# A change to a kernel

A Trainium2 kernel in Tile. Each change is traced through the code before it is run; then its result is given, and at the end why.

## The inputs

From the reference program:

~~~python
D_MODEL = 1024
BATCH = 1
SEQ = 512
DEPTH = 1
DEC_BATCH = 8
DEC_SEQ = 4
PAST_LEN = 2048
PAGE_SIZE = 128
D_MIX = D_MODEL
D_ATTN = D_MIX // 2
D_GMLP = D_MIX - D_ATTN
HEAD_DIM = 64
N_HEADS = D_ATTN // HEAD_DIM
N_KV = 2
GQA = N_HEADS // N_KV
WINDOW = 128
ROPE_THETA = 10000.0
CHUNK = 128
G_DIM = 64
G_HEADS = D_GMLP // G_DIM
D_FF = 2816
EPS = 1e-6
Q_W = N_HEADS * HEAD_DIM
KV_W = N_KV * HEAD_DIM
D_IN = Q_W + 2 * KV_W + 2 * D_GMLP
kernel_name = "hymba_swa_sink_gmlp_macaron_step"
_first_inputs = setup_inputs
_narrow_inputs = setup_inputs
~~~

The reference program's inputs, by name, type and shape:

~~~text
x_prompt: float32 [1, 512, 1024]
x_sample: float32 [8, 4, 1024]
cache_k_win: float32 [1, 8, 128, 2, 64]
cache_v_win: float32 [1, 8, 128, 2, 64]
norm_ffn1: float32 [1, 1024]
ffn1_gate: float32 [1, 1024, 2816]
ffn1_up: float32 [1, 1024, 2816]
ffn1_down: float32 [1, 2816, 1024]
norm_mix: float32 [1, 1024]
w_in: float32 [1, 1024, 1792]
attn_sinks: float32 [1, 8]
gmlp_v_norm: float32 [1, 512]
gmlp_w_s: float32 [1, 8, 128, 128]
gmlp_b_s: float32 [1, 8, 128]
norm_attn_out: float32 [1, 512]
norm_gmlp_out: float32 [1, 512]
w_out: float32 [1, 1024, 1024]
norm_ffn2: float32 [1, 1024]
ffn2_gate: float32 [1, 1024, 2816]
ffn2_up: float32 [1, 1024, 2816]
ffn2_down: float32 [1, 2816, 1024]
norm_final: float32 [1024]
~~~

## The kernel

This version passes the check below.

~~~python
import numpy as np
import concourse.bass as bass
import concourse.tile as tile
from concourse import mybir
F32 = mybir.dt.float32
F32R = mybir.dt.float32r
AF = mybir.ActivationFunctionType
ALU = mybir.AluOpType
PSUM = bass.MemoryType.PSUM
D = 1024
ND = 8
DFF = 2816
NF = 22
NP = 512
NSMP = 32
NT = NP + NSMP
HT = NT // 2
EPS = 1e-6
CHUNKS = [(0, 6), (6, 6), (12, 6), (18, 4)]
P_MM = 113.4
RAW_BUFS = 5
W_BUFS = 5
class Prog:
    def __init__(self, tc, a):
        self.tc = tc
        self.nc = tc.nc
        self.a = a
        self.side = []
        self.credit = 0.0
        self.n3 = 0
        self.deferred = []
    def tick(self, ns):
        self.credit += ns
        while self.side and self.credit >= self.side[0][1]:
            self.credit = 0.0
            self._advance()
    def _advance(self):
        g = self.side[0][0]
        try:
            self.side[0][1] = next(g)
        except StopIteration:
            self.side.pop(0)
    def drain(self):
        while self.side:
            self._advance()
        self.credit = 0.0
    def add_side(self, gen, first=0.0):
        if not self.side:
            self.credit = 0.0
        self.side.append([gen, first])
    def defer(self, holder, fn):
        self.deferred.append(fn)
        self.flush(holder, 2)
    def flush(self, holder, keep=0):
        while self.deferred and ("R" in holder or len(self.deferred) > keep):
            if "R" not in holder:
                self.drain()
            self.deferred.pop(0)()
    def stream(self, units):
        self.units = units
        self.pieces = []
        for ui, (ap, nk) in enumerate(units):
            for c in range(2):
                self.pieces.append((ui, c, nk))
        self.raw = {}
        self.w = {}
        self.next_load = 0
        self.next_hi = 0
        self.next_lo = 0
    def load_one(self, parts=1):
        i = self.next_load
        if i >= len(self.pieces):
            return
        self.next_load += 1
        ui, c, nk = self.pieces[i]
        t = self.p_raw.tile([128, 1024], F32, tag="raw", name=f"raw{i}")
        w = nk * 128 // parts
        for j in range(parts):
            self.nc.sync.dma_start(out=t[:, j * w:(j + 1) * w], in_=self.units[ui][0][:, c, j * w:(j + 1) * w])
        self.raw[i] = t
    def conv_hi(self, parts=1):
        i = self.next_hi
        if i >= len(self.pieces):
            return
        self.next_hi += 1
        w = self.pieces[i][2] * 128 // parts
        h = self.p_w.tile([128, 1024], F32R, tag="wh", name=f"wh{i}")
        for j in range(parts):
            self.nc.scalar.activation(h[:, j * w:(j + 1) * w], self.raw[i][:, j * w:(j + 1) * w], AF.Copy)
        self.w[i] = [h, None]
    def conv_lo(self, parts=1):
        i = self.next_lo
        if i >= len(self.pieces):
            return
        self.next_lo += 1
        w = self.pieces[i][2] * 128 // parts
        l = self.p_w.tile([128, 1024], F32R, tag="wl", name=f"wl{i}")
        for j in range(parts):
            s = slice(j * w, (j + 1) * w)
            self.nc.vector.tensor_tensor(l[:, s], self.raw[i][:, s], self.w[i][0][:, s], op=ALU.subtract)
        self.w[i][1] = l
        del self.raw[i]
        self.load_one()
    def conv_step(self):
        self.conv_lo()
        self.conv_hi()
    def gemm_T(self, acc, piece, off, rhs_h, rhs_l, order, gs=(0, 1)):
        mm = self.nc.tensor.matmul
        wh, wl = self.w[piece]
        n = len(order)
        for i, k in enumerate(order):
            ws = slice((off + k) * 128, (off + k) * 128 + 128)
            first, last = i == 0, i == n - 1
            h, l = rhs_h(k), rhs_l(k)
            for g in gs:
                mm(acc[:, g, :HT], wh[:, ws], h[:, g * HT:(g + 1) * HT], start=first, stop=False)
            for g in gs:
                mm(acc[:, g, :HT], wh[:, ws], l[:, g * HT:(g + 1) * HT], start=False, stop=False)
            for g in gs:
                mm(acc[:, g, :HT], wl[:, ws], h[:, g * HT:(g + 1) * HT], start=False, stop=last)
            self.tick(3 * len(gs) * P_MM)
    def acc(self, name, three=False):
        if three:
            self.n3 += 1
            if self.n3 % 3 == 0:
                return self.p_sp.tile([128, 2, 512], F32, tag="sp", name=name)
        return self.p_acc.tile([128, 2, 512], F32, tag="acc", name=name)
    @staticmethod
    def g2(ap):
        return ap.rearrange("p (g n) -> p g n", g=2)
    def rstat(self, ss, n, tag, holder):
        nc = self.nc
        pss = self.p_ms.tile([128, 8], F32, tag="tr", name=f"pss_{tag}")
        for s in range(5):
            t0 = min(s * 128, NT - 128)
            nc.tensor.matmul(pss[:, s:s + 1], ss[:, t0:t0 + 128], self.ones[:, 0:1], start=True, stop=True)
        nc.tensor.matmul(pss[0:32, 5:6], ss[:, NP:NT], self.ones[:, 0:1], start=True, stop=True)
        var = self.p_st.tile([128, 6], F32, tag="var", name=f"var_{tag}")
        rs = self.p_st.tile([128, 6], F32, tag="rs", name=f"rs_{tag}")
        nc.gpsimd.memset(var[:, 5:6], 1.0)
        nc.vector.tensor_scalar(var[:, 0:5], pss[:, 0:5], 1.0 / n, EPS, op0=ALU.mult, op1=ALU.add)
        nc.vector.tensor_scalar(var[0:32, 5:6], pss[0:32, 5:6], 1.0 / n, EPS, op0=ALU.mult, op1=ALU.add)
        nc.gpsimd.tensor_tensor(rs, var, self.mhalf, op=ALU.pow)
        dg = self.p_st.tile([128, 5, 128], F32, tag="sq", name=f"dg_{tag}")
        nc.vector.tensor_tensor(dg, self.ident[:, None, :].to_broadcast([128, 5, 128]),
                                rs[:, 0:5][:, :, None].to_broadcast([128, 5, 128]), op=ALU.mult)
        holder["rs"] = rs
        yield 3600.0
        b0 = self.p_ms.tile([128, 512], F32, tag="tr", name=f"rb0_{tag}")
        b1 = self.p_ms.tile([128, 512], F32, tag="po", name=f"rb1_{tag}")
        nc.tensor.matmul(b0, self.ones, dg[:, 0:4, :], start=True, stop=True)
        nc.tensor.matmul(b1[:, 0:128], self.ones, dg[:, 4, :], start=True, stop=True)
        R = self.p_st.tile([128, NT], F32, tag="R", name=f"R_{tag}")
        nc.scalar.copy(R[:, 0:NP], b0)
        nc.vector.tensor_copy(R[:, NP:NT], b1[:, 96:128])
        holder["R"] = R
    def sq_acc(self, x_ap, ss, first, tag):
        nc = self.nc
        if first:
            nc.scalar.activation(ss, x_ap, AF.Square)
            return
        n = x_ap.shape[-1]
        sq = self.p_st.tile([128, 5, 128], F32, tag="sq", name=f"sq_{tag}")
        sq = sq.rearrange("p a b -> p (a b)")[:, 0:n]
        nc.scalar.activation(sq, x_ap, AF.Square)
        nc.vector.tensor_tensor(ss, ss, sq, op=ALU.add)
    def split_gain(self, x_ap, gcol, hi, lo):
        nc = self.nc
        nc.vector.tensor_scalar(hi, x_ap, gcol, None, op0=ALU.mult)
        nc.vector.scalar_tensor_tensor(out=lo, in0=x_ap, scalar=gcol, in1=hi, op0=ALU.mult, op1=ALU.subtract)
    def down(self, tag, ci, f0, nf, pc, H, post, final):
        nc = self.nc
        last = ci == len(CHUNKS) - 1
        def add_half(ad, m, gs):
            lo, hi = gs[0] * HT, gs[-1] * HT + HT
            xm = self.x[:, m, lo:hi]
            v = (lambda t: self.g2(t)) if len(gs) == 2 else (lambda t: t)
            src = ad[:, :, :HT] if len(gs) == 2 else ad[:, gs[0], :HT]
            nc.vector.scalar_tensor_tensor(out=v(xm), in0=src, scalar=0.5, in1=v(xm), op0=ALU.mult, op1=ALU.add)
        groups = [(0,), (1,)] if last and final else [(0, 1)]
        for gs in groups:
            for m in range(ND):
                p, off = (pc + m, 0) if nf > 4 else (pc + m // 2, (m % 2) * nf)
                ad = self.acc(f"ad{tag}_{ci}_{m}_{gs[0]}", True)
                self.gemm_T(ad, p, off, lambda k: H[f0 + k][0], lambda k: H[f0 + k][1], range(nf), gs)
                add_half(ad, m, gs)
                if last:
                    if final:
                        final(m, gs[0])
                    else:
                        post(m)
                if nf > 4 or m % 2:
                    self.conv_step()
    def ffn(self, tag, piece0, holder, post, final=None):
        nc = self.nc
        tc = self.tc
        st = {}
        with tc.tile_pool(name=f"h_{tag}", bufs=1) as p_h, tc.tile_pool(name=f"f_{tag}", bufs=2) as p_f:
            H = {}
            pc = piece0
            for ci, (f0, nf) in enumerate(CHUNKS):
                for f in range(f0, f0 + nf):
                    ag = self.acc(f"ag{tag}_{f}", True)
                    self.gemm_T(ag, pc, 0, self.rh, self.rl, range(ND))
                    self.conv_step()
                    s = p_f.tile([128, NT], F32, tag="s", name=f"s{tag}_{f}")
                    def ev_gate(ag=ag, s=s):
                        nc.vector.tensor_tensor(self.g2(s), ag[:, :, :HT], self.g2(holder["R"]), op=ALU.mult)
                        nc.scalar.activation(s, s, AF.Silu)
                    self.defer(holder, ev_gate)
                    pc += 1
                    au = self.acc(f"au{tag}_{f}", True)
                    self.gemm_T(au, pc, 0, self.rh, self.rl, range(ND))
                    self.conv_step()
                    pc += 1
                    H[f] = (p_h.tile([128, NT], F32R, tag="hh", bufs=8, name=f"hh{tag}_{f}"),
                            p_h.tile([128, NT], F32R, tag="hl", bufs=8, name=f"hl{tag}_{f}"))
                    hp = p_f.tile([128, NT], F32, tag="hp", name=f"hp{tag}_{f}")
                    def ev_up(au=au, s=s, hp=hp, h=H[f]):
                        nc.vector.tensor_tensor(s, s, holder["R"], op=ALU.mult)
                        nc.vector.tensor_tensor(self.g2(hp), au[:, :, :HT], self.g2(s), op=ALU.mult)
                        nc.scalar.activation(h[0], hp, AF.Copy)
                        nc.vector.tensor_tensor(h[1], hp, h[0], op=ALU.subtract)
                    self.defer(holder, ev_up)
                self.flush(holder)
                self.down(tag, ci, f0, nf, pc, H, post, final)
                pc += ND if nf > 4 else ND // 2
        return pc
    def rh(self, k):
        return self.xh[:, self.xo[k], :]
    def rl(self, k):
        return self.xl[:, self.xo[k], :]
    def post_norm(self, gains, ss, tag):
        def f(m):
            self.split_gain(self.x[:, m, :], gains[:, m:m + 1], self.rh(m), self.rl(m))
            self.sq_acc(self.x[:, m, :], ss, m == 0, f"{tag}{m}")
        return f
    def mix(self, pc, hold):
        nc = self.nc
        tc = self.tc
        a = self.a
        mm = nc.tensor.matmul
        g2 = self.g2
        from contextlib import ExitStack
        scratch = ExitStack()
        with tc.tile_pool(name="mx", bufs=1) as pm, tc.tile_pool(name="mxr", bufs=2) as pr, scratch:
            pb = scratch.enter_context(tc.tile_pool(name="mxb", bufs=2))
            def big(name):
                return pb.tile([128, 2304], F32, tag="big", name=name)
            rC, rS, maskp, masks, sinkb = self.pre
            kcv = big("kcv")[:, 0:2048].rearrange("p (i b s) -> p i b s", i=2, b=8)
            nc.gpsimd.dma_start(out=kcv, in_=a["kcv"])
            kct, vc = kcv[:, 0], kcv[:, 1]
            qT = pm.tile([128, 4, NT], F32, name="qT")
            yT = qT
            qs = pm.tile([128, 8, 4, 4], F32, name="qs")
            kT = pm.tile([128, NT], F32, name="kT")
            vt = pm.tile([128, 4, 128], F32, name="vt")
            vs = pm.tile([32, 128], F32, name="vs")
            gv = pm.tile([128, 5, 512], F32, name="gv")
            u = pm.tile([128, 4, NT], F32, name="u")
            ssa = self.p_st.tile([128, NT], F32, tag="ss", bufs=1, name="ssa")
            def t544(name):
                return pr.tile([128, NT], F32, tag="t", bufs=5, name=name)
            S = {}
            def exps(so, mx, sink, nh, w, key):
                st = pr.tile([128, 5, 8], F32, tag="smst", bufs=2, name=f"st{key}")
                nm, es, sm, mm_, rd = (st[:, i, :nh] for i in range(5))
                nc.vector.tensor_tensor(mm_, mx, sink, op=ALU.max)
                nc.vector.tensor_scalar(nm, mm_, -1.0, None, op0=ALU.mult)
                nc.vector.tensor_tensor(es, sink, mm_, op=ALU.subtract)
                nc.scalar.activation(es, es, AF.Exp)
                for h in range(nh):
                    nc.scalar.activation(so[:, h, :w], so[:, h, :w], AF.Exp, bias=nm[:, h:h + 1],
                                         accum_out=sm[:, h:h + 1])
                return st
            def norms(so, st, nh, w):
                es, sm, rd = st[:, 1, :nh], st[:, 2, :nh], st[:, 4, :nh]
                nc.vector.tensor_tensor(sm, sm, es, op=ALU.add)
                nc.vector.reciprocal(rd, sm)
                for h in range(nh):
                    nc.vector.tensor_scalar(so[:, h, :w], so[:, h, :w], rd[:, h:h + 1], None, op0=ALU.mult)
            def scores(n, jp):
                q0 = n * 128
                k0 = max(0, q0 - 128)
                w = q0 + 128 - k0
                if jp == 0:
                    S[n] = (big(f"so{n}")[:, 0:2048].rearrange("p (h s) -> p h s", h=8),
                            pr.tile([128, 8], F32, tag="mx", name=f"mx{n}"), w)
                so, mx, w = S[n]
                sp = self.p_sp.tile([128, 2, 512], F32, tag="sp", name=f"sp{n}_{jp}")
                for g in range(2):
                    gs = slice(g * 64, g * 64 + 64)
                    for jj in range(2):
                        j = jp * 2 + jj
                        mm(sp[:, g, jj * 256:jj * 256 + w], qT[gs, j, q0:q0 + 128], kT[gs, k0:k0 + w],
                           start=True, stop=True)
                for g in range(2):
                    for jj in range(2):
                        h = g * 4 + jp * 2 + jj
                        nc.vector.tensor_tensor_reduce(so[:, h, :w], sp[:, g, jj * 256:jj * 256 + w],
                                                       maskp[:, 256 - w:256], scale=0.125, scalar=-3.0e38,
                                                       op0=ALU.add, op1=ALU.max, accum_out=mx[:, h:h + 1])
            def probs(n):
                so, mx, w = S[n]
                S["st", n] = exps(so, mx, sinkb, 8, w, n)
            def pnorm(n):
                so, mx, w = S[n]
                norms(so, S["st", n], 8, w)
            def transp(n, kb, g):
                so, mx, w = S[n]
                tp = self.p_ms.tile([128, 512], F32, tag=("tr", "po")[g], name=f"tp{n}_{kb}_{g}")
                for j in range(4):
                    nc.tensor.transpose(tp[:, j * 128:(j + 1) * 128],
                                        so[:, g * 4 + j, kb * 128:(kb + 1) * 128], self.ident)
                t = t544(f"PT{n}_{kb}_{g}")[:, 0:512]
                nc.scalar.copy(t, tp)
                S["PT", n, kb, g] = t
            def pv(n):
                nkb = S[n][2] // 128
                po = self.p_ms.tile([128, 512], F32, tag="tr", name=f"po{n}")
                for kb in range(nkb):
                    for g in range(2):
                        mm(po[g * 64:(g + 1) * 64, :], vt[:, n - nkb + 1 + kb, g * 64:(g + 1) * 64],
                           S["PT", n, kb, g], start=(kb == 0), stop=(kb == nkb - 1))
                nc.vector.tensor_copy(yT[:, :, n * 128:(n + 1) * 128], po.rearrange("p (j q) -> p j q", j=4))
            def sample_scores1():
                qsv = qs.rearrange("p b j t -> p (b j t)")
                sp = self.p_sp.tile([128, 2, 512], F32, tag="sp", name="sps")
                for b in range(8):
                    for g in range(2):
                        gs = slice(g * 64, g * 64 + 64)
                        mm(sp[:, g, b * 16:(b + 1) * 16], kct[gs, b, :], qsv[gs, b * 16:(b + 1) * 16],
                           start=True, stop=True)
                sT = t544("sT")[:, 0:256].rearrange("p (g k) -> p g k", g=2)
                nc.scalar.copy(sT, sp[:, :, 0:128])
                S["sT"] = sT
            def sample_scores2():
                qsv = qs.rearrange("p b j t -> p (b j t)")
                sT = S["sT"]
                sr = self.p_sp.tile([128, 2, 512], F32, tag="sp", name="srow")
                for g in range(2):
                    gs = slice(g * 64, g * 64 + 64)
                    nc.tensor.transpose(sr[:, g, 0:128], sT[:, g, :], self.ident)
                    mm(sr[:, g, 128:160], qsv[gs, :], kT[gs, NP:NT], start=True, stop=True)
                so = t544("sos")[:, 0:320].rearrange("p (g k) -> p g k", g=2)
                mx = pr.tile([128, 8], F32, tag="mx", name="mxs")
                for g in range(2):
                    nc.vector.tensor_tensor_reduce(so[:, g, :], sr[:, g, 0:160], masks, scale=0.125,
                                                   scalar=-3.0e38, op0=ALU.add, op1=ALU.max,
                                                   accum_out=mx[:, g:g + 1])
                S["s"] = (so, exps(so, mx[:, 0:2], self.cols[:, 40:42], 2, 160, "s"))
            def sample_T():
                so, st = S["s"]
                norms(so, st, 2, 160)
                tp = self.p_ms.tile([128, 512], F32, tag="tr", name="tps")
                for g in range(2):
                    nc.tensor.transpose(tp[:, g * 128:(g + 1) * 128], so[:, g, 0:128], self.ident)
                    nc.tensor.transpose(tp[0:32, 256 + g * 128:256 + (g + 1) * 128], so[:, g, 128:160], self.ident)
                t = t544("PTs")
                nc.vector.tensor_copy(t[:, 0:256], tp[:, 0:256])
                nc.vector.tensor_copy(t[0:32, 256:512], tp[0:32, 256:512])
                S["sPT"] = t
            def sample_pv():
                t = S["sPT"]
                po = self.p_ms.tile([128, 512], F32, tag="po", name="pos")
                for g in range(2):
                    gs = slice(g * 64, g * 64 + 64)
                    mm(po[gs, 0:128], vs[:, gs], t[0:32, 256 + g * 128:384 + g * 128], start=True, stop=False)
                    for b in range(8):
                        mm(po[gs, b * 16:(b + 1) * 16], vc[:, b, gs], t[:, g * 128 + b * 16:g * 128 + (b + 1) * 16],
                           start=False, stop=(b == 7))
                nc.vector.tensor_copy(yT[:, :, NP:NT].rearrange("p j (b t) -> p j b t", b=8),
                                      po[:, 0:128].rearrange("p (b j t) -> p j b t", b=8, j=4))
            def k_out():
                tp = self.p_ms.tile([128, 512], F32, tag="po", name="tpk")
                nc.tensor.transpose(tp[:, 0:128], kT[:, 384:512], self.ident)
                nc.tensor.transpose(tp[0:32, 128:256], kT[:, NP:NT], self.ident)
                ko = t544("ko")[:, 0:256].rearrange("p (g k) -> p g k", g=2)
                nc.vector.tensor_copy(ko[:, 0, :], tp[:, 0:128])
                nc.vector.tensor_copy(ko[0:32, 1, :], tp[0:32, 128:256])
                nc.gpsimd.dma_start(out=a["kwp"], in_=ko[:, 0, :])
                for b in range(8):
                    nc.gpsimd.dma_start(out=a["kws"][b, 124:128, :], in_=ko[b * 4:(b + 1) * 4, 1, :])
            def v_out(part):
                if part == 0:
                    tp = self.p_ms.tile([128, 512], F32, tag="tr", name="tpv")
                    for s in range(4):
                        nc.tensor.transpose(tp[:, s * 128:(s + 1) * 128], vT[:, s * 128:(s + 1) * 128], self.ident)
                    nc.vector.tensor_copy(vt, tp.rearrange("p (s d) -> p s d", s=4))
                    return
                tp = self.p_ms.tile([128, 512], F32, tag="po", name="tpvs")
                nc.tensor.transpose(tp[0:32, 0:128], vT[:, NP:NT], self.ident)
                nc.vector.tensor_copy(vs, tp[0:32, 0:128])
                nc.gpsimd.dma_start(out=a["vwp"], in_=vt[:, 3, :])
                for b in range(8):
                    nc.gpsimd.dma_start(out=a["vws"][b, 124:128, :], in_=vs[b * 4:(b + 1) * 4, :])
            def y_sq(src, ss, tag):
                for i in range(4):
                    self.sq_acc(src[:, i, :], ss, i == 0, f"{tag}{i}")
                yield 0.0
            def y_split():
                for i in range(4):
                    self.split_gain(yT[:, i, :], self.cols[:, 32 + i:33 + i], self.xh[:, 8 + i, :],
                                    self.xl[:, 8 + i, :])
            def y_apply(o, src, gcol, hd):
                R = hd["R"]
                def lo(i):
                    nc.vector.tensor_tensor(self.xl[:, o + i, :], src[:, i, :], self.xh[:, o + i, :],
                                            op=ALU.subtract)
                for i in range(4):
                    nc.vector.scalar_tensor_tensor(out=src[:, i, :], in0=src[:, i, :], scalar=gcol[:, i:i + 1],
                                                   in1=R, op0=ALU.mult, op1=ALU.mult)
                    nc.scalar.activation(self.xh[:, o + i, :], src[:, i, :], AF.Copy)
                    if i:
                        lo(i - 1)
                lo(3)
            def gv_act():
                nc.gpsimd.memset(ssv, 1.0)
                for s in range(5):
                    tn = 128 if s < 4 else 32
                    nc.scalar.activation(gv[:tn, s, :], gv[:tn, s, :], AF.Gelu_apprx_tanh)
                for s in range(5):
                    tn = 128 if s < 4 else 32
                    sqv = t544(f"sqv{s}")
                    nc.scalar.activation(sqv[:tn, 0:512], gv[:tn, s, :], AF.Square, accum_out=ssv[:tn, s:s + 1])
            def gv_norm(wts):
                nc.vector.tensor_scalar(ssv, ssv, 1.0 / 512, EPS, op0=ALU.mult, op1=ALU.add)
                nc.gpsimd.tensor_tensor(rv, ssv, self.mhalf, op=ALU.pow)
                for s in range(5):
                    tn = 128 if s < 4 else 32
                    nc.vector.scalar_tensor_tensor(out=gv[:tn, s, :], in0=gv[:tn, s, :], scalar=rv[:tn, s:s + 1],
                                                   in1=wts["gvg"][:tn, :], op0=ALU.mult, op1=ALU.mult)
                nc.gpsimd.dma_start(out=a["gvp"], in_=gv[:, 3, :])
                nc.gpsimd.dma_start(out=a["gvs"], in_=gv[:32, 4, :])
            def spatial_weights():
                t = big("sgw")
                w = {"gvg": t[:, 0:512], "wst": t[:, 512:1536].rearrange("p (h t) -> p h t", h=8),
                     "bst": t[:, 1536:2048].rearrange("p (i t) -> p i t", i=4),
                     "wss": t[0:32, 2048:2304].rearrange("p (h t) -> p h t", h=8)}
                nc.gpsimd.dma_start(out=w["gvg"], in_=a["gvg"].to_broadcast([128, 512]))
                nc.gpsimd.dma_start(out=w["wst"], in_=a["wst"])
                nc.gpsimd.dma_start(out=w["wss"], in_=a["wss"])
                for e in range(2):
                    nc.gpsimd.dma_start(out=w["bst"][e * 64:(e + 1) * 64],
                                        in_=a["bs"][e:e + 1].to_broadcast([64, 4, 128]))
                for n, q in (("wst", 128), ("wss", 32)):
                    nc.gpsimd.affine_select(out=w[n], in_=w[n], pattern=[[0, 8], [1, q]], base=0,
                                            channel_multiplier=-1, compare_op=ALU.is_ge, fill=0.0)
                return w
            def spatial(w, mt):
                for i in range(4):
                    mp = self.p_ms.tile([128, 512], F32, tag="tr", name=f"mp{i}")
                    msp = self.p_ms.tile([128, 512], F32, tag="po", name=f"msp{i}")
                    for c in range(4):
                        for e in range(2):
                            h = 2 * i + e
                            mm(mp[e * 64:(e + 1) * 64, c * 128:(c + 1) * 128], gv[:, c, h * 64:(h + 1) * 64],
                               w["wst"][:, h, :], start=True, stop=True)
                    for e in range(2):
                        h = 2 * i + e
                        mm(msp[e * 64:(e + 1) * 64, 0:32], gv[0:32, 4, h * 64:(h + 1) * 64], w["wss"][:, h, :],
                           start=True, stop=True)
                    nc.vector.tensor_tensor(mt[:, i, 0:NP].rearrange("p (c t) -> p c t", c=4),
                                            mp.rearrange("p (c t) -> p c t", c=4),
                                            w["bst"][:, i:i + 1, :].to_broadcast([128, 4, 128]), op=ALU.add)
                    nc.vector.tensor_tensor(mt[:, i, NP:NT].rearrange("p (b t) -> p b t", b=8),
                                            msp[:, 0:32].rearrange("p (b t) -> p b t", b=8),
                                            w["bst"][:, i:i + 1, 0:4].to_broadcast([128, 8, 4]), op=ALU.add)
                    yield 1000.0
            def u_gelu(j):
                nc.scalar.activation(u[:, j, :], u[:, j, :], AF.Gelu_apprx_tanh)
            def mixing():
                sample_scores1()
                yield 600.0
                v_out(0)
                yield 200.0
                k_out()
                yield 500.0
                scores(0, 0)
                yield 500.0
                v_out(1)
                yield 800.0
                sample_scores2()
                yield 800.0
                scores(0, 1)
                yield 1500.0
                sample_T()
                probs(0)
                yield 1500.0
                sample_pv()
                yield 300.0
                scores(1, 0)
                yield 1300.0
                scores(1, 1)
                pnorm(0)
                yield 2000.0
                for n in range(4):
                    for kb in range(S[n][2] // 128):
                        for g in range(2):
                            transp(n, kb, g)
                            yield 500.0
                    if n < 3:
                        probs(n + 1)
                    else:
                        gv_act()
                        S["gelu"] = 1
                        for j in range(4):
                            if ("u", j) in S:
                                u_gelu(j)
                    yield 500.0
                    pv(n)
                    if n < 2:
                        yield 300.0
                        scores(n + 2, 0)
                        yield 1300.0
                        scores(n + 2, 1)
                        yield 1500.0
                    else:
                        yield 3000.0
                    if n < 3:
                        pnorm(n + 1)
                    if n == 2:
                        w = spatial_weights()
                    yield 1500.0
                gv_norm(w)
                yield from y_sq(yT, ssa, "a")
                y_split()
                yield 5000.0
                mt = big("mt")[:, 0:2176].rearrange("p (i t) -> p i t", i=4)
                yield from spatial(w, mt)
                yield from self.rstat(ssa, 512, "a", hold_a)
                S["mt"] = mt
                yield 0.0
            def gmlp_tail():
                mt = S["mt"]
                for i in range(4):
                    nc.vector.tensor_tensor(u[:, i, :], u[:, i, :], mt[:, i, :], op=ALU.mult)
                ssg = self.p_st.tile([128, NT], F32, tag="ss", bufs=1, name="ssg")
                yield from y_sq(u, ssg, "g")
                yield 4500.0
                yield from self.rstat(ssg, 512, "g", hold_g)
                y_apply(4, u, self.cols[:, 36:40], hold_g)
            ssv = pm.tile([128, 6], F32, name="ssv")
            rv = pm.tile([128, 6], F32, name="rv")
            hold_a = {}
            hold_g = {}
            CR, SR = rC, rS
            vT = t544("vT")
            kq = [("k", 0), ("q", 0), ("q", 1), ("q", 2), ("q", 3), ("v", 0)]
            def ev_z(i, kind, j, ac):
                R = hold["R"]
                if i == 0:
                    nc.vector.tensor_tensor(CR, rC, R, op=ALU.mult)
                    nc.vector.tensor_tensor(SR, rS, R, op=ALU.mult)
                if kind == "v":
                    nc.vector.tensor_tensor(g2(vT), ac[:, :, :HT], g2(R), op=ALU.mult)
                    return
                rot = t544(f"rot{i}")
                for b in range(4):
                    nc.scalar.copy(g2(rot[b * 32:(b + 1) * 32, :]), ac[(b ^ 1) * 32:(b ^ 1) * 32 + 32, :, :HT])
                zc = t544(f"zc{i}")
                nc.vector.tensor_tensor(g2(zc), ac[:, :, :HT], g2(CR), op=ALU.mult)
                nc.vector.tensor_tensor(rot, rot, SR, op=ALU.mult)
                if kind == "k":
                    nc.vector.tensor_tensor(kT, zc, rot, op=ALU.add)
                else:
                    nc.vector.tensor_tensor(qT[:, j, 0:NP], zc[:, 0:NP], rot[:, 0:NP], op=ALU.add)
                    nc.vector.tensor_tensor(qs[:, :, j, :],
                                            zc[:, NP:NT].rearrange("p (b t) -> p b t", b=8),
                                            rot[:, NP:NT].rearrange("p (b t) -> p b t", b=8), op=ALU.add)
            for i, (kind, j) in enumerate(kq):
                ac = self.acc(f"z{kind}{j}", True)
                self.gemm_T(ac, pc, 0, self.rh, self.rl, range(ND))
                pc += 1
                self.conv_step()
                self.defer(hold, lambda i=i, kind=kind, j=j, ac=ac: ev_z(i, kind, j, ac))
            self.flush(hold)
            R = hold["R"]
            rs = hold["rs"]
            def tok_gemm(out, s, p):
                t0, tn = s * 128, (128 if s < 4 else 32)
                for k in range(ND):
                    wh, wl = self.w[p + k // 4]
                    ws = slice((k % 4) * 256, (k % 4) * 256 + 256)
                    oo = out[:tn, 0, 0:256]
                    xh, xl = self.xh[:, k, t0:t0 + tn], self.xl[:, k, t0:t0 + tn]
                    mm(oo, xh, wh[:, ws], start=(k == 0), stop=False)
                    mm(oo, xh, wl[:, ws], start=False, stop=False)
                    mm(oo, xl, wh[:, ws], start=False, stop=(k == ND - 1))
                    self.tick(3 * 107.0)
            self.add_side(mixing(), 2000.0)
            for gh in range(2):
                for s in range(5):
                    ac = self.acc(f"zg{gh}{s}")
                    tok_gemm(ac, s, pc)
                    tn, col = (128, rs[:, s:s + 1]) if s < 4 else (32, rs[0:32, 5:6])
                    nc.vector.tensor_scalar(gv[:tn, s, gh * 256:(gh + 1) * 256], ac[:tn, 0, 0:256], col, None,
                                            op0=ALU.mult)
                self.conv_step()
                self.conv_step()
                pc += 2
            S["gv"] = 1
            for j in range(4):
                ac = self.acc(f"zu{j}")
                self.gemm_T(ac, pc, 0, self.rh, self.rl, range(ND))
                pc += 1
                nc.vector.tensor_tensor(g2(u[:, j, :]), ac[:, :, :HT], g2(R), op=ALU.mult)
                S["u", j] = 1
                if "gelu" in S:
                    u_gelu(j)
                self.conv_step()
            self.drain()
            self.add_side(gmlp_tail())
            self.xo = [0, 1, 2, 3, 8, 9, 10, 11]
            for half in range(2):
                yo = 8 if half == 0 else 4
                for m in range(ND):
                    if half == 1 and m == 0:
                        self.drain()
                        ss2 = self.p_st.tile([128, NT], F32, tag="ss", bufs=1, name="ss2")
                        post = self.post_norm(self.cols[:, 16:24], ss2, "n3")
                    ac = self.acc(f"o{half}{m}", True)
                    self.gemm_T(ac, pc + m // 2, (m % 2) * 4, lambda k: self.xh[:, yo + k, :],
                                lambda k: self.xl[:, yo + k, :], range(4))
                    xm = self.x[:, m, :]
                    if half == 0:
                        t = t544(f"oa{m}")
                        nc.vector.tensor_tensor(g2(t), ac[:, :, :HT], g2(hold_a["R"]), op=ALU.mult)
                        nc.vector.tensor_tensor(xm, xm, t, op=ALU.add)
                    else:
                        nc.vector.tensor_tensor(g2(xm), ac[:, :, :HT], g2(xm), op=ALU.add)
                    if half == 1:
                        post(m)
                    if m % 2:
                        self.conv_step()
                pc += 4
        return pc, ss2
    def run(self):
        nc = self.nc
        tc = self.tc
        a = self.a
        P = 128
        units = []
        for l in (1, 2):
            for ci, (f0, nf) in enumerate(CHUNKS):
                for f in range(f0, f0 + nf):
                    units.append((a[f"wgu{l}"][f], 8))
                for mp in range(4 if nf > 4 else 2):
                    units.append((a[f"wd{l}_{ci}"][mp], nf if nf > 4 else 2 * nf))
            if l == 1:
                for i in range(7):
                    units.append((a["win"][i], 8))
                for i in range(4):
                    units.append((a["wout"][i], 8))
        self.stream(units)
        from contextlib import ExitStack
        with ExitStack() as ctx:
            pool = lambda name, bufs, **k: ctx.enter_context(tc.tile_pool(name=name, bufs=bufs, **k))
            self.p_c = pool("const", 1)
            self.p_raw = pool("raw", RAW_BUFS)
            self.p_w = pool("w", W_BUFS)
            self.p_st = pool("st", 2)
            self.p_acc = pool("acc", 2, space=PSUM)
            self.p_sp = pool("sp", 1, space=PSUM)
            self.p_ms = pool("ms", 1, space=PSUM)
            ctx.enter_context(tc.manual_schedule())
            self.x = self.p_c.tile([128, ND, NT], F32, name="x")
            self.xh = self.p_c.tile([128, 12, NT], F32R, name="xh")
            self.xl = self.p_c.tile([128, 12, NT], F32R, name="xl")
            self.xo = list(range(ND))
            self.cols = self.p_c.tile([128, 48], F32, name="cols")
            self.ident = self.p_c.tile([128, 128], F32, name="ident")
            nc.scalar.dma_start(out=self.cols, in_=a["cols"])
            self.load_one(2)
            for k in range(ND):
                nc.sync.dma_start(out=self.x[:, k, :], in_=a["x"][:, k, :])
                if k == 3:
                    self.load_one()
            for _ in range(RAW_BUFS - 2):
                self.load_one()
            nc.gpsimd.dma_start(out=self.ident, in_=a["ident"])
            self.ones = self.p_c.tile([128, 128], F32, name="ones")
            nc.vector.memset(self.ones, 1.0)
            self.mhalf = self.p_c.tile([128, 6], F32, name="mhalf")
            nc.vector.memset(self.mhalf, -0.5)
            p_pre = pool("pre", 1)
            self.pre = []
            for n, w in (("rope_c", NT), ("rope_s", NT), ("mask_p", 256), ("mask_s", 160), ("sinks", 8)):
                t = p_pre.tile([128, w], F32, name=f"pre_{n}")
                src = a["sinks"].to_broadcast([128, 8]) if n == "sinks" else a[n]
                nc.gpsimd.dma_start(out=t, in_=src)
                self.pre.append(t)
            nc.gpsimd.dma_start(out=a["kws"][:, 0:124, :], in_=a["kc"][:, 4:128, :])
            nc.gpsimd.dma_start(out=a["vws"][:, 0:124, :], in_=a["vcr"][:, 4:128, :])
            ss = self.p_st.tile([128, NT], F32, tag="ss", bufs=1, name="ss0")
            self.conv_hi(2)
            for k in range(ND):
                g = self.cols[:, k:k + 1]
                nc.scalar.activation(self.rh(k), self.x[:, k, :], AF.Copy, scale=g)
                if k == 0:
                    self.conv_lo(2)
                nc.vector.scalar_tensor_tensor(out=self.rl(k), in0=self.x[:, k, :], scalar=g, in1=self.rh(k),
                                               op0=ALU.mult, op1=ALU.subtract)
                if k == 4:
                    self.conv_hi()
            self.conv_lo()
            for k in range(ND):
                self.sq_acc(self.x[:, k, :], ss, k == 0, f"n1{k}")
                if k == 4:
                    self.conv_hi()
            self.conv_step()
            self.conv_step()
            h1 = {}
            self.add_side(self.rstat(ss, D, "n1", h1), 9500.0)
            ss1 = self.p_st.tile([128, NT], F32, tag="ss", bufs=1, name="ss1")
            pc = self.ffn("a", 0, h1, self.post_norm(self.cols[:, 8:16], ss1, "n2"))
            h2 = {}
            self.add_side(self.rstat(ss1, D, "n2", h2), 4500.0)
            pc, ss2 = self.mix(pc, h2)
            h3 = {}
            self.add_side(self.rstat(ss2, D, "n3", h3), 4500.0)
            ss3 = self.p_st.tile([128, NT], F32, tag="ss", bufs=1, name="ss3")
            def fin(m, g):
                self.sq_acc(self.x[:, m, g * HT:(g + 1) * HT], ss3[:, g * HT:(g + 1) * HT], m == 0, f"fin{m}{g}")
                if m == ND - 1:
                    gen = self.final_norm(ss3, g)
                    if g == 0:
                        self.add_side(gen, 1500.0)
                    else:
                        self.drain()
                        for _ in gen:
                            pass
            self.ffn("b", pc, h3, None, fin)
    def final_norm(self, ss, g):
        nc = self.nc
        t0 = g * HT
        offs = [0, 128, HT - 128]
        pss = self.p_ms.tile([128, 512], F32, tag="tr", name=f"pssf{g}")
        for s, o in enumerate(offs):
            nc.tensor.matmul(pss[:, s:s + 1], ss[:, t0 + o:t0 + o + 128], self.ones[:, 0:1], start=True, stop=True)
        var = self.p_st.tile([128, 6], F32, tag="var", name=f"varf{g}")
        rs = self.p_st.tile([128, 6], F32, tag="rs", name=f"rsf{g}")
        nc.vector.tensor_scalar(var[:, 0:3], pss[:, 0:3], 1.0 / D, EPS, op0=ALU.mult, op1=ALU.add)
        nc.gpsimd.tensor_tensor(rs[:, 0:3], var[:, 0:3], self.mhalf[:, 0:3], op=ALU.pow)
        dg = self.p_st.tile([128, 5, 128], F32, tag="sq", name=f"dgf{g}")
        nc.vector.tensor_tensor(dg[:, 0:3, :], self.ident[:, None, :].to_broadcast([128, 3, 128]),
                                rs[:, 0:3][:, :, None].to_broadcast([128, 3, 128]), op=ALU.mult)
        yield 3000.0
        pR = self.p_ms.tile([128, 512], F32, tag="po", name=f"pRf{g}")
        for s, o in enumerate(offs):
            nc.tensor.matmul(pR[:, o:o + 128], self.ones, dg[:, s, :], start=True, stop=True)
        yield 0.0
        for m in range(ND):
            xm = self.x[:, m, t0:t0 + HT]
            nc.vector.scalar_tensor_tensor(out=xm, in0=xm, scalar=self.cols[:, 24 + m:25 + m], in1=pR[:, 0:HT],
                                           op0=ALU.mult, op1=ALU.mult)
            nc.sync.dma_start(out=self.a["y"][:, m, t0:t0 + HT], in_=xm)
            if m % 2:
                yield 600.0
def _tables():
    inv = np.float32(10000.0) ** (-np.arange(0, 64, 2, dtype=np.float32) / np.float32(64))
    pos = np.concatenate([np.arange(NP), 2048 + np.tile(np.arange(4), 8)]).astype(np.float32)
    ang = inv[:, None] * pos[None, :]
    c, s = np.cos(ang).astype(np.float32), np.sin(ang).astype(np.float32)
    rope = np.stack([np.tile(c, (4, 1)), np.concatenate([-s, s, -s, s])])
    qi, sj = np.arange(128)[:, None], np.arange(256)[None, :]
    dist = 128 + qi - sj
    mask_p = np.where((dist >= 0) & (dist < 128), 0.0, -1e30).astype(np.float32)
    r = np.arange(128)
    rb, rt = r // 16, r % 4
    c1 = np.where(np.arange(128)[None, :] >= rt[:, None] + 1, 0.0, -1e30)
    nb, nt = np.arange(32) // 4, np.arange(32) % 4
    c2 = np.where((nb[None, :] == rb[:, None]) & (nt[None, :] <= rt[:, None]), 0.0, -1e30)
    mask_s = np.concatenate([c1, c2], axis=1).astype(np.float32)
    return rope.astype(np.float32), mask_p, mask_s
def _arrange(i):
    C = np.ascontiguousarray
    f = {n: np.asarray(v) for n, v in i.items()}
    d = {}
    xt = np.concatenate([f["x_prompt"][0], f["x_sample"].reshape(NSMP, D)]).T
    d["x"] = C(xt.reshape(ND, 128, NT).transpose(1, 0, 2))
    for l in (1, 2):
        g = f[f"ffn{l}_gate"][0].reshape(ND, 128, NF, 128)
        u = f[f"ffn{l}_up"][0].reshape(ND, 128, NF, 128)
        gu = np.stack([g, u])
        d[f"wgu{l}"] = C(gu.transpose(3, 2, 0, 1, 4).reshape(NF, 128, 2, ND * 128))
        dn = f[f"ffn{l}_down"][0].reshape(NF, 128, 4, 2, 128)
        for ci, (f0, nf) in enumerate(CHUNKS):
            t = dn[f0:f0 + nf]
            if nf > 4:
                d[f"wd{l}_{ci}"] = C(t.transpose(2, 1, 3, 0, 4).reshape(4, 128, 2, nf * 128))
            else:
                t = t.reshape(nf, 128, 2, 2, 2, 128)
                d[f"wd{l}_{ci}"] = C(t.transpose(2, 1, 3, 4, 0, 5).reshape(2, 128, 2, 2 * nf * 128))
    w = f["w_in"][0]
    q, k, v, u, gv = np.split(w, [512, 640, 768, 1280], axis=1)
    q = q.reshape(D, 2, 4, 64).transpose(0, 2, 1, 3).reshape(D, 512)
    lay = lambda t, n: t.reshape(ND, 128, n, 2, 128).transpose(2, 1, 3, 0, 4).reshape(n, 128, 2, ND * 128)
    gl = gv.reshape(2, 4, 128, 2, 256).transpose(3, 2, 0, 1, 4).reshape(2, 128, 2, 1024)
    d["win"] = C(np.concatenate([lay(np.concatenate([k, q, v], axis=1), 3), gl, lay(u, 2)]))
    wo = f["w_out"][0]
    wa = wo[:512].reshape(2, 4, 64, D).transpose(1, 0, 2, 3).reshape(512, D)
    wo = np.stack([wa, wo[512:]]).reshape(2, 4, 128, 2, 2, 2, 128)
    d["wout"] = C(wo.transpose(0, 3, 2, 4, 5, 1, 6).reshape(4, 128, 2, 1024))
    col = lambda n: f[n].reshape(-1, 128).T
    ga = f["norm_attn_out"].reshape(2, 4, 64).transpose(1, 0, 2).reshape(4, 128).T
    sk = f["attn_sinks"][0]
    sc = np.broadcast_to(sk.reshape(2, 1, 4, 1), (2, 8, 4, 4)).reshape(2, 128).T
    d["cols"] = C(np.concatenate([col("norm_ffn1"), col("norm_mix"), col("norm_ffn2"), col("norm_final"),
                                  ga, col("norm_gmlp_out"), sc, np.zeros((128, 6), np.float32)], axis=1))
    d["sinks"] = C(sk.reshape(1, 8))
    kc, vc = f["cache_k_win"][0], f["cache_v_win"][0]
    d["kcv"] = C(np.stack([kc.transpose(2, 3, 0, 1).reshape(128, 8, 128),
                           vc.transpose(1, 0, 2, 3).reshape(128, 8, 128)], axis=1))
    d["kc"] = C(kc.reshape(8, 128, 128))
    d["vcr"] = C(vc.reshape(8, 128, 128))
    d["gvg"] = C(f["gmlp_v_norm"].reshape(1, 512))
    ws = f["gmlp_w_s"][0]
    d["wst"] = C(ws.transpose(2, 0, 1))
    wss = np.zeros((8, 4, 8, 8, 4), np.float32)
    for b in range(8):
        wss[b, :, :, b, :] = ws[:, :4, :4].transpose(2, 0, 1)
    d["wss"] = wss.reshape(32, 8, 32)
    d["bs"] = C(f["gmlp_b_s"][0].reshape(4, 2, 128).transpose(1, 0, 2))
    rope, d["mask_p"], d["mask_s"] = _tables()
    d["rope_c"], d["rope_s"] = C(rope[0]), C(rope[1])
    d["ident"] = np.eye(128, dtype=np.float32)
    return d
_OUTS = {"y": (128, ND, NT), "kwp": (128, 128), "vwp": (128, 128), "kws": (8, 128, 128), "vws": (8, 128, 128),
         "gvp": (128, 512), "gvs": (32, 512)}
def build(arrays):
    import concourse.bacc as bacc
    nc = bacc.Bacc("TRN2", target_bir_lowering=False, num_devices=1)
    a = {}
    for n, v in arrays.items():
        a[n] = nc.dram_tensor(n, v.shape, F32, kind="ExternalInput").ap()
    for n, s in _OUTS.items():
        a[n] = nc.dram_tensor(n, s, F32, kind="ExternalOutput").ap()
    with tile.TileContext(nc) as tc:
        Prog(tc, a).run()
    return nc
def kernel(**inputs):
    from concourse.bass_utils import run_bass_kernel_spmd
    arrays = _arrange(inputs)
    nc = build(arrays)
    o = run_bass_kernel_spmd(nc, [arrays], core_ids=[0]).results[0]
    y = o["y"].transpose(1, 0, 2).reshape(D, NT).T
    return (np.ascontiguousarray(y[:NP]).reshape(1, NP, D),
            np.ascontiguousarray(y[NP:]).reshape(8, 4, D),
            o["kwp"].reshape(1, 1, 128, 2, 64),
            o["vwp"].reshape(1, 1, 128, 2, 64),
            o["kws"].reshape(1, 8, 128, 2, 64),
            o["vws"].reshape(1, 8, 128, 2, 64),
            o["gvp"].reshape(1, 1, 128, 8, 64),
            o["gvs"].reshape(1, 8, 4, 8, 64))
~~~

## The check

Each version is built for the chip and then run in the instruction-level simulator with its race detector on. The run must end, and the outputs must be finite and agree with the reference within bounds. A version can fail by a data race, a semaphore race, a deadlock, NaN or inf, wrong values, a read of memory that it has not written, or a refusal by the build. The simulator fills memory that was never written with NaN and refuses most reads of bytes that still belong to an earlier tile. Tile gives a tile its slot at its first write; tiles of one tag take their slots in the order in which the code first writes them, while other ready work may be reordered; a deadlock over slots is found when the kernel is built.

## Change 1, to the kernel above

~~~diff
--- before.py
+++ after.py
@@ -398,7 +398,6 @@
             def y_sq(src, ss, tag):
                 for i in range(4):
                     self.sq_acc(src[:, i, :], ss, i == 0, f"{tag}{i}")
-                yield 0.0
             def y_split():
                 for i in range(4):
                     self.split_gain(yT[:, i, :], self.cols[:, 32 + i:33 + i], self.xh[:, 8 + i, :],
@@ -448,7 +447,7 @@
                     nc.gpsimd.affine_select(out=w[n], in_=w[n], pattern=[[0, 8], [1, q]], base=0,
                                             channel_multiplier=-1, compare_op=ALU.is_ge, fill=0.0)
                 return w
-            def spatial(w, mt):
+            def spatial(w, mt, ssg):
                 for i in range(4):
                     mp = self.p_ms.tile([128, 512], F32, tag="tr", name=f"mp{i}")
                     msp = self.p_ms.tile([128, 512], F32, tag="po", name=f"msp{i}")
@@ -467,6 +466,8 @@
                     nc.vector.tensor_tensor(mt[:, i, NP:NT].rearrange("p (b t) -> p b t", b=8),
                                             msp[:, 0:32].rearrange("p (b t) -> p b t", b=8),
                                             w["bst"][:, i:i + 1, 0:4].to_broadcast([128, 8, 4]), op=ALU.add)
+                    nc.vector.tensor_tensor(u[:, i, :], u[:, i, :], mt[:, i, :], op=ALU.mult)
+                    self.sq_acc(u[:, i, :], ssg, i == 0, f"g{i}")
                     yield 1000.0
             def u_gelu(j):
                 nc.scalar.activation(u[:, j, :], u[:, j, :], AF.Gelu_apprx_tanh)
@@ -523,22 +524,17 @@
                     if n == 2:
                         w = spatial_weights()
                     yield 1500.0
+                y_split()
+                y_sq(yT, ssa, "a")
                 gv_norm(w)
-                yield from y_sq(yT, ssa, "a")
-                y_split()
-                yield 5000.0
+                while "u" not in S:
+                    yield 300.0
+                yield 1500.0
+                yield from self.rstat(ssa, 512, "a", hold_a)
                 mt = big("mt")[:, 0:2176].rearrange("p (i t) -> p i t", i=4)
-                yield from spatial(w, mt)
-                yield from self.rstat(ssa, 512, "a", hold_a)
-                S["mt"] = mt
-                yield 0.0
-            def gmlp_tail():
-                mt = S["mt"]
-                for i in range(4):
-                    nc.vector.tensor_tensor(u[:, i, :], u[:, i, :], mt[:, i, :], op=ALU.mult)
                 ssg = self.p_st.tile([128, NT], F32, tag="ss", bufs=1, name="ssg")
-                yield from y_sq(u, ssg, "g")
-                yield 4500.0
+                yield from spatial(w, mt, ssg)
+                yield 2000.0
                 yield from self.rstat(ssg, 512, "g", hold_g)
                 y_apply(4, u, self.cols[:, 36:40], hold_g)
             ssv = pm.tile([128, 6], F32, name="ssv")
@@ -610,8 +606,7 @@
                 if "gelu" in S:
                     u_gelu(j)
                 self.conv_step()
-            self.drain()
-            self.add_side(gmlp_tail())
+            S["u"] = 1
             self.xo = [0, 1, 2, 3, 8, 9, 10, 11]
             for half in range(2):
                 yo = 8 if half == 0 else 4
@@ -623,17 +618,20 @@
                     ac = self.acc(f"o{half}{m}", True)
                     self.gemm_T(ac, pc + m // 2, (m % 2) * 4, lambda k: self.xh[:, yo + k, :],
                                 lambda k: self.xl[:, yo + k, :], range(4))
-                    xm = self.x[:, m, :]
-                    if half == 0:
+                    if m % 2:
+                        self.conv_step()
+                    def ev_a(m=m, ac=ac):
+                        xm = self.x[:, m, :]
                         t = t544(f"oa{m}")
                         nc.vector.tensor_tensor(g2(t), ac[:, :, :HT], g2(hold_a["R"]), op=ALU.mult)
                         nc.vector.tensor_tensor(xm, xm, t, op=ALU.add)
+                    if half == 0:
+                        self.defer(hold_a, ev_a)
                     else:
+                        xm = self.x[:, m, :]
                         nc.vector.tensor_tensor(g2(xm), ac[:, :, :HT], g2(xm), op=ALU.add)
-                    if half == 1:
                         post(m)
-                    if m % 2:
-                        self.conv_step()
+                self.flush(hold_a)
                 pc += 4
         return pc, ss2
     def run(self):
~~~

### Trace

1. The hunks, in order.
 - `y_sq` loses `yield 0.0` and becomes a plain function. It touches tags "sq" and "ss".
 - `spatial(w, mt, ssg)` gains a multiply into `u[:, i, :]` and `sq_acc` into `ssg`. It touches `u`, `mt`, "sq" and "ss".
 - `mixing` now calls `y_split()`, `y_sq`, then `gv_norm(w)`, and waits on `while "u" not in S`. After that come rstat "a", `mt`, `ssg`, spatial, rstat "g" and `y_apply`. `gmlp_tail` is gone.
 - After the `u` loop, `self.drain()` and `add_side(gmlp_tail())` are replaced by `S["u"] = 1`.
 - In the output GEMMs, half 0 is evacuated through deferred `ev_a`, `conv_step` comes earlier, and `self.flush(hold_a)` follows each half. PSUM tags "acc" and "sp" are held for longer.

2. `y_sq` call sites. The remaining call is `y_sq(yT, ssa, "a")`, a direct call. Without a `yield` it runs at once, and no `yield from y_sq` is left. This closes.

3. The new multiply in `spatial`. All operands are SBUF F32 on the Vector engine, `[128, 544]`. `mt[:, i, 0:NP]` and `mt[:, i, NP:NT]` are both written just above it. `u[:, i, :]` is written by the `zu` evacuation, and its Gelu is issued either in the `u` loop or from `mixing`. Spatial sits behind the `"u"` wait, so all four exist. `("u", j)` is a different key from `"u"`, so the wait cannot pass early. `ssg` takes the one "ss" slot after rstat "a" has read `ssa` in its first part. `ss2` is created after `self.drain()` at half 1, m 0. Closed.

4. Can `while "u" not in S` spin for ever? It would if `drain()` ran before the key is set. Between `add_side(mixing(), 2000.0)` and `S["u"] = 1` no `defer`, `flush` or `drain` is called; only ticks advance it. Each tick sets `credit = 0.0` on an advance and the loop then needs 300. No endless loop.

5. With the drain removed, has `mixing` reached `y_split()` when the first output GEMM is traced? That GEMM uses `yo = 8` and reads `self.xh[:, 8 + k, :]` and `self.xl[:, 8 + k, :]`. These planes are written only by `y_split`: the FFN and the initial loop use `self.xo = list(range(ND))`, planes 0 to 7. The side generator must therefore be counted. `add_side` finds the list empty and sets credit to 0. An advance discards any excess credit.

6. Token GEMMs: 2 x 5 x 8 = 80 ticks of 321. Cumulative tick T at each action:
 - wait 2000, 7 ticks, `sample_scores1` at T7; 600, T9 `v_out(0)`; 200, T10 `k_out`; 500, T12 `scores(0,0)`; 500, T14 `v_out(1)`; 800, T17 `sample_scores2`; 800, T20 `scores(0,1)`.
 - 1500 needs 5 ticks (1605): T25 `sample_T`; 1500, T30 `sample_pv`; 300, T31 `scores(1,0)`; 1300 needs 5 (4 give 1284): T36 `scores(1,1)`; 2000, T43 first transpose of n=0.
 - n=0: 500, T45 second transpose; T47 `probs(1)`; T49 `pv(0)`; 300, T50 `scores(2,0)`; 1300, T55; 1500, T60 `pnorm(1)`; 1500, T65 first transpose of n=1.
 - n=1: T67, T69, T71 transposes; T73 `probs(2)`; T75 `pv(1)`; 300, T76 `scores(3,0)`; then 1300 is pending with 4 x 321 = 1284 at T80, 16 short.

7. `u` GEMMs: 4 x 8 = 32 ticks of 3 x 2 x 113.4 = 680.4. Cumulative tick U:
 - U1 `scores(3,1)`; 1500 needs 3 ticks (2041.2): U4 `pnorm(2)`; 1500, U7 first transpose of n=2.
 - n=2: each 500 takes one tick: U8, U9, U10 transposes; U11 `probs(3)`; U12 `pv(2)`; 3000 needs 5 (4 give 2721.6): U17 `pnorm(3)` and `spatial_weights`; 1500, U20 first transpose of n=3.
 - n=3: U21, U22, U23 transposes; U24 `gv_act`; U25 `pv(3)`; 3000, U30, where nothing is traced and `yield 1500.0` follows; that needs 3 ticks, so `y_split` falls on U33.
 The `u` loop ends at U32 with credit 1360.8 < 1500. `y_split` is missed by one tick.

8. What is traced next? `S["u"] = 1`, then `self.acc("o00", True)`, then `gemm_T` with `range(4)`. In it the six k=0 matmuls are issued before `self.tick(...)`. They read `xh[:, 8, :]` and `xl[:, 8, :]`. Only the tick after them is U33; it runs `y_split`, which writes planes 8 to 11. So k=1 to 3 see written data, while k=0 reads planes with no earlier writer. Can scheduling save it? Dependencies follow trace order, so the later write is ordered after the read (a WAR), never before it; and `tc.manual_schedule()` is active. The removed `self.drain()` was what forced `y_split` ahead.

9. What do the bytes hold? `xh` and `xl` live in the `const` pool, whose tiles are never recycled, and both already have a slot from planes 0 to 7. Planes 8 to 11 hold no earlier tile's data, so no stale-tile refusal applies. They are memory never written, which the simulator fills with NaN. The matmul with `start=True` puts NaN into the `o00` accumulator, over both 272-column groups. `ev_a` then adds it into `x[:, 0, :]`, which feeds norm 3 and `y`.

10. Remaining place: deferral and PSUM slots. `defer` keeps two. `o00`, `o01` and `o02` hold at most two "acc" slots and one "sp" slot. On the third call, if `hold_a` has no "R", `flush` drains. The drain uses only `p_ms` tags "tr" and "po", since all `scores` work ended at U1. By then `S["u"]` is set, so the drain ends. `y_apply` overwrites planes 4 to 7, whose last old readers, the `zu` GEMMs, were traced earlier. `conv_step` before the deferred evacuation still follows the piece's matmuls. No cycle here.

11. Weighing. The k=0 matmuls of `o00` read attention planes before `y_split` writes them. The tick counts are constants, so this holds on every schedule. No build refusal, race or deadlock was found ahead of it. The bytes are a kind of unwritten read, but they are met as the NaN fill flowing into a matmul rather than as a refused stale-tile read. The forecast is NaN on the way, with an uninitialised-read report as the nearest alternative.

Verdict before the run: it produces NaN or inf (chance of passing: 4 in 100).

### Result

The version read memory that it had not written, or went out of bounds.

~~~text
RuntimeError: Attempt to read data for sbuf tensor xh_79 (id: 7) accessed memory that's uninitialized
~~~

## Trying a fix

Step 8 found it: `xh_79` is `self.xh`, and the uninitialized read fits `o00` at k=0 reading plane 8 before `y_split`. The repair must trace `y_split` before the first output GEMM without draining the rest of `mixing`, which the change wants overlapped.

~~~diff
--- before.py
+++ after.py
@@ -526,4 +526,5 @@
                     yield 1500.0
                 y_split()
+                S["ys"] = 1
                 y_sq(yT, ssa, "a")
                 gv_norm(w)
@@ -608,4 +609,6 @@
                 self.conv_step()
             S["u"] = 1
+            while "ys" not in S:
+                self.tick(300.0)
             self.xo = [0, 1, 2, 3, 8, 9, 10, 11]
             for half in range(2):
~~~

The loop ticks until `y_split` has been traced, so planes 8 to 11 have writers before `o00`, whatever the count. `S["u"]` is already set, so `mixing` stops at its 1500 wait and the rest still overlaps. The loop ends because the key precedes any later wait. The residual risk is a fault in the newly interleaved deferral or slots of "ss", "sq" and "acc"; three pending accumulators fit the three slots, so passing is likely. Chance of passing: 88 in 100.

The patched version passed the check.

The run confirms that tracing `y_split()` before `o00` removes the refusal, and the new interleaving also passed; the patched version was not run on a chip. It cures the fault: one `self.tick(300.0)` lifts the credit from 1360.8 past 1500, and `y_sq` and `gv_norm` come in the same advance. `rstat` and `spatial` can still interleave with half 0. Half 1 keeps its `self.drain()`, so no second place needs mending.

## Why change 1 failed

The rule comes from the code and the message: a reader traced before the first writer gets no dependency on it. In the original kernel `self.drain()` protected the same GEMM. On a chip (not run) the k=0 term would use leftover SBUF bytes in place of the attention output, so `y` would be harmed too.

The trace in hindsight. The cause was reached, but the predicted form was not: the forecast was NaN, and the run stopped at the uninitialized read itself. Steps 7 and 8 decided it, and their count holds.

False: step 9, "The matmul with `start=True` puts NaN into the `o00` accumulator"; the simulator refused the read, so no product was reported. Step 11, "they are met as the NaN fill flowing into a matmul", ranked the uninitialized-read report second; it came first. Both rested on a guess about how the checker treats never-written bytes, which the result settles.

Step 5's "These planes are written only by `y_split`" holds only up to this GEMM: after `self.xo` is changed, `post(m)` in half 1 writes planes 8 to 11 too, which does not alter the finding.

No second fault was named. The patched version's pass agrees with step 4's and step 10's findings of no endless loop and no slot cycle.

To carry over. When a change removes a full drain of a tick-driven side generator, check that the writer of every plane that a later reader takes is traced before that reader: count the ticks to the generator's position there, or tick until a flag shows that the writer has been traced. A first read of never-written bytes can be refused before any NaN appears.
